# A change to a kernel

A Trainium2 kernel in Tile. Each change is traced through the code before it is run; then its result is given, and at the end why.

## The inputs

From the reference program:

~~~python
D_MODEL = 1024
BATCH = 1
SEQ = 1024
DEPTH = 1
GRID_W = 64
CTX_LEN = 256
EPS = 1e-6
SSD_HEADS = 16
SSD_HEAD_DIM = 64
SSD_INNER = SSD_HEADS * SSD_HEAD_DIM
SSD_GROUPS = 2
SSD_HPG = SSD_HEADS // SSD_GROUPS
SSD_STATE = 128
SSD_CONV = 3
SSD_CHUNK = 128
BC_WIDTH = SSD_GROUPS * SSD_STATE
XBC_WIDTH = SSD_INNER + 2 * BC_WIDTH
DA_HEADS = 4
DA_QK_DIM = 64
DA_V_DIM = 2 * DA_QK_DIM
DA_INNER = DA_HEADS * DA_V_DIM
Q_BLOCK = 128
ROPE_BASE = 10000.0
ROPE_AXIS_DIM = DA_QK_DIM // 2
MIX_WIDTH = SSD_INNER + DA_INNER
SPLITS = (SSD_INNER,
          SSD_INNER + XBC_WIDTH,
          SSD_INNER + XBC_WIDTH + 2 * SSD_HEADS,
          SSD_INNER + XBC_WIDTH + 2 * SSD_HEADS + DA_INNER,
          SSD_INNER + XBC_WIDTH + 2 * SSD_HEADS + 2 * DA_INNER)
IN_WIDTH = SPLITS[-1] + DA_INNER
D_FF = 2816
FFN_CONV = 3
kernel_name = 'hybrid_ssd_diffattn_dit_block'
F32 = jnp.float32
_first_inputs = setup_inputs
~~~

The reference program's inputs, by name, type and shape:

~~~text
x: float32 [1, 1024, 1024]
c: float32 [1, 1024]
ctx: float32 [1, 256, 1024]
c_ctx: float32 [1024]
w_mod: float32 [1, 1024, 6144]
b_mod: float32 [1, 6144]
norm1_g: float32 [1, 1024]
w_in: float32 [1, 1024, 4128]
conv_w: float32 [1, 3, 1536]
conv_b: float32 [1, 1536]
a_log: float32 [1, 2, 16]
dt_bias: float32 [1, 2, 16]
d_skip: float32 [1, 2, 16]
ssd_norm_g: float32 [1, 1024]
lam_q1: float32 [1, 64]
lam_k1: float32 [1, 64]
lam_q2: float32 [1, 64]
lam_k2: float32 [1, 64]
subln_g: float32 [1, 128]
w_out: float32 [1, 1536, 1024]
norm2_g: float32 [1, 1024]
w_up: float32 [1, 1024, 5632]
ffn_conv_w: float32 [1, 3, 2816]
ffn_conv_b: float32 [1, 2816]
w_down: float32 [1, 2816, 1024]
final_g: float32 [1024]
~~~

## The kernel

This version passes the check below. Parts that the changes do not touch are left out, as marked.

~~~python
import math
from contextlib import ExitStack
import numpy as np
import concourse.bass as bass
import concourse.tile as tile
from concourse import mybir
F32 = mybir.dt.float32
F32R = mybir.dt.float32r
AF = mybir.ActivationFunctionType
ALU = mybir.AluOpType
AX = mybir.AxisListType
PSUM = bass.MemoryType.PSUM
DRAM = bass.MemoryType.DRAM
P = 128
D = 1024
KT = D // P
SEQ = 1024
CTX = 256
TOK = SEQ + CTX
NT = TOK // P
CT = CTX // P
NL = SEQ // P
NH = 16
HD = 64
INNER = 1024
NG = 2
NS = 128
DA_H = 4
QK = 64
VD = 128
FF = 2816
NJ = FF // P
EPS = 1e-6
# ... lines 34 to 65 stand in the diff
            kw["space"] = space
        if space is None:
            kw["side"] = side
        if space is DRAM:
            kw.pop("reuse_waits")
        return es.enter_context(self.tc.tile_pool(**kw))
    def stat_pool(self, es, name, bufs):
        p = self.pool(es, name, bufs, space=PSUM)
        return lambda n: p.tile([P, 512], F32, tag="st", name=n)
    def split(self, hi, lo, src, lo_eng=None):
# ... lines 76 to 88 stand in the diff
            self.tc.keep_in_program_order(ins)
        return ins
    def mm(self, out, lhsT, rhs, start=True, stop=True):
        self.pe(self.nc.tensor.matmul(out, lhsT=lhsT, rhs=rhs, start=start, stop=stop))
    def mm3(self, out, lhs, rhs, first, last):
        self.mm(out, lhs[0], rhs[0], first, False)
        self.mm(out, lhs[1], rhs[0], False, False)
        self.mm(out, lhs[0], rhs[1], False, last)
    def dense(self, out, w, xhi, xlo, t0, n):
        kt = w[0].shape[1]
        for k in range(kt):
            self.mm3(out, (w[0][:, k, :], w[1][:, k, :]),
                     (xhi[:, k, t0:t0 + n], xlo[:, k, t0:t0 + n]), k == 0, k == kt - 1)
    def col_sums(self, sp, pp, src):
        *_, part = self.col_sum_steps(sp, pp, src, len(src))
        return part
    def col_sum_steps(self, sp, pp, src, n):
        nc = self.nc
        for i, s in enumerate(src):
            m = s.shape[-1]
            sq = sp.tile([P, 512], F32, name="sq", bufs=self.sq_bufs)
            nc.scalar.activation(sq[:, :m], s, AF.Square)
            yield
            if i == 0:
                ps = pp("cs_ps")
            j = i % 4
            self.pe(nc.tensor.matmul(ps[32 * j:32 * j + 32, :m], lhsT=self.ones[:, :32], rhs=sq[:, :m], start=i < 4,
                                     stop=i >= n - 4, tile_position=(0, 32 * j)))
        part = sp.tile([P, 512], F32, name="part", bufs=1)
        nc.scalar.copy(part[:, :m], ps[:, :m])
        yield part[:, :m]
    def col_rstd(self, sp, pp, part, n_feat, s0=None):
        nc = self.nc
        nb = part.shape[-1] // P
        ps = pp("cr_ps")
        rhs = self.inv32[:, 0:2] if s0 is None else self.gsel
        w = 2 if s0 is None else 4
        for b in range(nb):
            self.mm(ps[:, b * w:b * w + w], part[:, b * P:(b + 1) * P], rhs)
        rs = sp.tile([P, 4, w], F32, name="rcol", bufs=2)
        rs = rs[:, :nb, :]
        ms = ps[:, :nb * w].rearrange("p (b w) -> p b w", w=w)
        if s0 is None:
            nc.scalar.activation(rs, ms, AF.Sqrt, bias=self.eps[:, 0:1], scale=1.0 / n_feat)
        else:
            nc.vector.tensor_tensor(out=rs, in0=s0, in1=s0, op=ALU.mult)
            nc.vector.tensor_scalar_mul(rs, rs, n_feat * EPS)
            nc.vector.tensor_tensor(out=rs, in0=ms, in1=rs, op=ALU.add)
            nc.scalar.activation(rs, rs, AF.Sqrt, scale=1.0 / n_feat)
        nc.vector.reciprocal(out=rs, in_=rs)
        return rs
    def bcast_cols(self, sp, pp, rs, h):
        nc = self.nc
        dg = sp.tile([P, 4, P], F32, name="dg", bufs=self.dg_bufs)
        nb = rs.shape[1]
        for b in range(nb):
            nc.vector.tensor_scalar_mul(dg[:, b, :], self.ident, rs[:, b, h:h + 1])
        ps = pp("bc_ps")
        ps = ps[:, :nb * P]
        self.mm(ps, self.ones, dg[:, :nb, :].rearrange("p b t -> p (b t)"))
        return ps
    def rstd_steps(self, sp, pp, src, n, n_feat, out=None):
        for part in self.col_sum_steps(sp, pp, src, n):
            yield
        rs = self.col_rstd(sp, pp, part, n_feat)
        yield
        bc = self.bcast_cols(sp, pp, rs, 0)
        if out is None:
            out = sp.tile([P, 512], F32, name="rs", bufs=2)
        out = out[:, :bc.shape[-1]]
        self.nc.scalar.copy(out, bc)
        yield out
    def token_rstd(self, sp, pp, src, n_feat):
        *_, out = self.rstd_steps(sp, pp, src, len(src), n_feat)
        return out
    def build(self):
        with ExitStack() as es:
            self.consts(es)
            hw, att, ssd = ExitStack(), ExitStack(), ExitStack()
            self.startup(hw)
            self.wp = self.pool(hw, "wp", side="right")
            with ExitStack() as e:
                self.inproj(e)
            e_pm, e_pa = ExitStack(), ExitStack()
            self.pm = self.pool(e_pm, "pm", 3, space=PSUM)
            self.pa = self.pool(e_pa, "pa", 2, space=PSUM)
            self.pin = True
            at = self.attention(att)
# ... lines 177 to 189 stand in the diff
            debt += fill * gap
            while debt > 0:
                cost = next(filler, None)
                if cost is None:
                    if not drain:
                        return
                    break
                debt -= cost
    def consts(self, es):
        nc, io = self.nc, self.io
        cp = self.cp = self.pool(es, "cp")
        self.dp = self.pool(es, "dp", space=DRAM)
        self.w_raw, self.w_split = 2, 3
        self.sq_bufs = self.dg_bufs = 2
        def ld(name, shape, src=None, eng=None):
            t = cp.tile(shape, F32, name="c_" + name)
            (eng or nc.gpsimd).dma_start(t, io[name] if src is None else src)
            return t
        self.cc = cp.tile([P, KT, 2], F32, name="cc")
        nc.scalar.dma_start(self.cc[:, :, 0], io["c_col"])
        nc.scalar.dma_start(self.cc[:, :, 1], io["cctx_col"])
        self.masks = ld("masks", [P, 3, P], eng=nc.scalar)
# ... lines 212 to 215 left out
        nc.vector.tensor_reduce(out=self.gsel, in_=self.ident.rearrange("p (g r) -> p g r", r=32), axis=AX.X, op=ALU.add)
# ... lines 217 to 231 left out
        bc = lambda n: io[n].broadcast_to([P, 32])
# ... lines 233 to 236 left out
        for i, n in enumerate(("lq1", "lk1", "lq2", "lk2")):
            nc.gpsimd.dma_start(lamv[:, i, :], io[n].broadcast_to([P, QK]))
# ... lines 239 to 245 left out
        self.subg8 = cp.tile([P, 1], F32, name="subg8")
        nc.vector.tensor_scalar_mul(self.subg8, self.subg, 1.0 - LAM_INIT)
        lj = cp.tile([P, 2, QK], F32, name="lj")
        ls = cp.tile([P, 2], F32, name="ls")
        for i in range(2):
            nc.vector.tensor_tensor(out=lj[:, i, :], in0=lamv[:, 2 * i, :], in1=lamv[:, 2 * i + 1, :], op=ALU.mult)
        nc.vector.tensor_reduce(out=ls, in_=lj, axis=AX.X, op=ALU.add)
        nc.scalar.activation(ls, ls, AF.Exp)
        self.nlam = cp.tile([P, 1], F32, name="nlam")
        nc.vector.tensor_sub(self.nlam, ls[:, 1:2], ls[:, 0:1])
        nc.vector.tensor_scalar_add(self.nlam, self.nlam, -LAM_INIT)
        self.sc = cp.tile([P, KT, 2], F32, name="sc")
        nc.scalar.activation(self.sc, self.cc, AF.Silu)
        self.s0 = cp.tile([P, NL, DA_H], F32, name="s0")
# ... lines 260 to 262 left out
        self.vd = self.dp.tile([DA_H, 2, P, NT, VD], F32R, name="vd")
        self.qd = self.dp.tile([2, 4, 2, 2, 32, SEQ], F32R, name="qd")
        self.kd = self.dp.tile([2, 4, 2, 2, 32, TOK], F32R, name="kd")
        self.xtok = self.dp.tile([NT, P, INNER], F32, name="xtok")
        self.btok = self.dp.tile([NT, P, NG * NS], F32, name="btok")
        self.bt = self.dp.tile([NG, P, SEQ], F32, name="bt")
        self.ct = self.dp.tile([NG, P, SEQ], F32, name="ct")
        self.xs = self.dp.tile([KT, P, SEQ], F32, name="xs")
        self.zt = self.dp.tile([KT, P, SEQ], F32, name="zt")
        self.gd = self.dp.tile([NL, NG, P, 8, P], F32, name="gd")
# ... lines 273 to 279 stand in the diff
        self.ead = self.dp.tile([2, P, P], F32, name="ead")
    def startup(self, es):
        nc, io = self.nc, self.io
        self.hlp = self.pool(es, "hl", side="right")
        hl = self.hl = [self.hlp.tile([P, KT, SEQ], F32R, name=f"hl{i}") for i in range(2)]
        self.hc_es = ExitStack()
        hcp = self.pool(self.hc_es, "hc")
        hc = self.hc = [hcp.tile([P, KT, CTX], F32R, name=f"hc{i}") for i in range(2)]
        self.vw_es = ExitStack()
        self.vwp, self.vws = self.pool(self.vw_es, "vwp"), []
        with ExitStack() as e:
            sp = self.pool(e, "st", 2, side="right")
            pp = self.pool(e, "stp", 1, space=PSUM)
            p2 = self.stat_pool(e, "stq", 2)
            xc = sp.tile([P, KT, CTX], F32, bufs=1, name="xc")
            nc.sync.dma_start(xc, io["ctxT"])
            xl = sp.tile([P, KT, SEQ], F32, bufs=1, name="xl")
            for t in range(2):
                for k in range(0, KT, 4):
                    sl = (slice(None), slice(k, k + 4), slice(t * 512, (t + 1) * 512))
                    nc.sync.dma_start(xl[sl], io["xT"][sl])
            parts = ((1, xc, hc, 0, CTX), (0, xl, hl, 0, 512), (0, xl, hl, 512, 512))
            def mod(g):
                pm = pp.tile([P, 256], F32, name="pm")
                nc.vector.memset(pm, 0.0)
                for k in range(KT):
                    wm = sp.tile([P, D], F32, bufs=4, name="wm")
                    nc.sync.dma_start(wm, io["wmA"][g, k])
                    for j in range(4):
                        nc.tensor.matmul(pm[32 * j:32 * j + 2, :], lhsT=self.sc[:, k, :],
# ... lines 310 to 312 left out
                nc.vector.tensor_copy(msb, pm)
# ... lines 314 to 316 left out
                for v in range(2):
# ... lines 318 to 323 left out
                    ks = slice(4 * g, 4 * g + 4)
# ... lines 325 to 345 left out
    def load_v(self, half):
        nc = self.nc
        raw = self.vwp.tile([P, KT, 272], F32, name="vraw", bufs=1)
# ... lines 349 to 377 left out
    def inproj(self, es):
        nc, io, dp = self.nc, self.io, self.dp
        hl, hc = self.hl, self.hc
        es.callback(self.hc_es.close)
        with ExitStack() as e:
# ... lines 383 to 423 left out
            gp = self.pool(e, "gpp")
            with ExitStack() as e2:
# ... lines 426 to 428 left out
                for pair in range(2):
                    for u0, ctx, dst in ((U_K, True, self.kd), (U_Q, False, self.qd)):
                        (ca, la), (cb, lb) = unit(u0 + 2 * pair, ctx), unit(u0 + 2 * pair + 1, ctx)
                        def put(ab, r, t0, n):
                            hi = rp.tile([P, 512], F32R, name="rhi", bufs=3)
                            lo = rp.tile([P, 512], F32R, name="rlo", bufs=3)
# ... lines 435 to 446 left out
                        for t in range(2):
                            sl = slice(t * 512, (t + 1) * 512)
# ... lines 449 to 463 left out
            with ExitStack() as e2:
                cvp = self.pool(e2, "cv", 2)
                def to_tok(u, y):
                    st = cvp.tile([P, NT, P], F32, name="st")
                    for i0 in range(0, NT, 4):
                        n = min(4, NT - i0)
                        pt = pp.tile([P, 4, P], F32, tag="tr", name="ptr")
# ... lines 471 to 510 left out
        self.gate2, self.shift3, self.gate5 = self.modl[:, 0:8], self.modl[:, 8:16], self.modl[:, 24:32]
# ... lines 512 to 514 left out
    def dt_prep(self, pp):
# ... lines 516 to 520 left out
        with ExitStack() as e:
# ... lines 522 to 537 left out
            v.scalar_tensor_tensor(out=dt, in0=t[3], scalar=2.0, in1=dt, op0=ALU.mult, op1=ALU.add)
            self.acum = cp.tile(SH, F32, name="acum")
            da, acum, atot = t[0], self.acum, t[2]
            v.tensor_tensor(out=da, in0=dt, in1=an, op=ALU.mult)
            self.dte = cp.tile(SH, F32, name="dte")
            self.cd = cp.tile(SH, F32, name="cd")
            for d, tri in ((0, self.tri_f), (1, self.tri_b)):
                for lhs, o in ((tri, acum), (self.ones, atot)):
                    ps = pp.tile([P, 512], F32, tag="tr", name="psd")
                    nc.tensor.matmul(ps[:, :160], lhsT=lhs, rhs=da[:, d].rearrange("p t h -> p (t h)"), start=True, stop=True)
                    v.tensor_copy(o[:, d].rearrange("p t h -> p (t h)"), ps[:, :160])
                ps = pp.tile([P, 512], F32, tag="tr", name="psa")
                nc.tensor.matmul(ps[:, :P], lhsT=da[:, d, CT:, :].rearrange("p t h -> p (t h)"), rhs=tri, start=True, stop=True)
                row = tp.tile([P, 2, P], F32, name=f"row{d}")
                v.tensor_scalar_mul(row[:, 0, :], ps[:, :P], -1.0)
# ... lines 553 to 557 left out
            v.tensor_tensor(out=self.dte, in0=self.dte, in1=dt, op=ALU.mult)
            nc.scalar.activation(self.cd, atot, AF.Exp)
    def zproj(self, es):
        nc = self.nc
        zp = self.pool(es, "zp", 2, side="right")
        for u in range(KT):
            w = self.load_w(self.io["wU"][U_Z + u])
            for t in range(2):
                p = self.pm.tile([P, 512], F32, tag="mm", name="pz")
                sl = slice(t * 512, (t + 1) * 512)
                for k in range(KT):
                    self.mm3(p, (w[0][:, k, :], w[1][:, k, :]), (self.hl[0][:, k, sl], self.hl[1][:, k, sl]),
                             k == 0, k == KT - 1)
                    if k < KT - 1:
                        yield 0.65
                zo = zp.tile([P, 512], F32, name="zo")
                nc.scalar.activation(zo, p, AF.Tanh, scale=0.5)
                nc.vector.scalar_tensor_tensor(out=zo, in0=zo, scalar=1.0, in1=p, op0=ALU.add, op1=ALU.mult)
# ... lines 576 to 582 stand in the diff
            pair, hh = divmod(h, 2)
            S, K = [], []
            for c in range(2):
                hc = 2 * hh + c
                s = ap.tile([P, SEQ], F32R, name="S")
                nc.sync.dma_start(r32(s), r32(self.qd[pair, hc].rearrange("a b r t -> (a b r) t")))
                k2 = []
                for part in range(2):
                    kt = ap.tile([P, TOK], F32R, name=f"K{part}")
                    for dup in range(2):
                        nc.sync.dma_start(r32(kt[dup * 64:(dup + 1) * 64, :]),
                                          r32(self.kd[pair, hc, part].rearrange("b r t -> (b r) t")))
                    k2.append(kt)
                S.append(s), K.append(k2)
            v = []
            for s in range(2):
                vt = ap.tile([P, NT, VD], F32R, name=f"V{s}")
                nc.sync.dma_start(r32(vt), r32(self.vd[h, s]))
                v.append(vt)
            return S, K, v
        def scores(n, c, st):
            h, qt = divmod(n, NL)
            S, K, _ = heads[h]
            sc = self.pa.tile([P, TOK], F32, tag="sc", name="sc", bufs=1)
            for o, w in ((0, 512), (512, 512), (1024, 256)):
                for i in range(2):
# ... lines 609 to 623 stand in the diff
            tr = self.pa.tile([P, 4, P], F32, tag="tr", name="tr")
            for i in range(m):
                kt = gi * 4 + i
# ... lines 627 to 633 stand in the diff
            po = self.pa.tile([P, 512], F32, tag="tr", name="po")
            for kt in range(NT):
                g, i = divmod(kt, 4)
                self.mm3(po[:, :256], (v[0][:, kt, :], v[1][:, kt, :]), (wt[g][0][:, i, :], wt[g][1][:, i, :]),
                         kt == 0, kt == NT - 1)
            oo = ap.tile([P, 256], F32, name="oo")
            nc.scalar.copy(oo, po[:, :256])
            nc.sync.dma_start(self.od[h][:, (qt - 1) * P:(qt + 1) * P], oo)
        n_all = DA_H * NL
        wt, done, prev = None, None, None
        for n in range(n_all + 2):
            if n < n_all:
                if n % NL == 0:
                    heads[n // NL] = load_head(n // NL)
                if n == 0:
                    yield n, FIRST_GAP
                st = ap.tile([P, 8], F32, name="stat", bufs=4)
                e0 = scores(n, 0, st)
            if done is not None:
# ... lines 653 to 655 left out
            else:
                long = True
                yield n, 3.3 if n < n_all else 2.0
            if prev is not None:
                m, pst, pex = prev
                w = weigh(m, pst, pex)
            if n < n_all:
                e1 = scores(n, 1, st)
            if prev is not None:
                if m % 2 == 0:
                    wt = [[ap.tile([P, 4, 256], F32R, name=f"wt{s}", bufs=4) for s in range(2)] for _ in range(3)]
                for gi in range(2):
                    transpose(m, w, wt, gi)
                yield n, 1.1 if long else 2.3
                transpose(m, w, wt, 2)
                if m % 2 == 1:
                    done = (m, wt)
# ... lines 673 to 679 stand in the diff
        def load_tok(i):
            xt = sp.tile([P, INNER], F32, name="xt", bufs=3)
            nc.sync.dma_start(xt, self.xtok[i])
            bt = sp.tile([P, NG * NS], F32, name="btk", bufs=3)
            nc.sync.dma_start(bt, self.btok[i])
            return xt, bt
        def h3(t):
            return t.rearrange("p (h d) -> p h d", d=HD)
        def state_prep(d, i, xt):
            xw = sp.tile([P, INNER], F32, name="xw")
            nc.gpsimd.tensor_tensor(out=h3(xw), in0=h3(xt), in1=bc_h(self.dte, d, i), op=ALU.mult)
            return xw
        def state(d, i, prev, xw, bt):
            hn = sp.tile([P, INNER], F32, name="H0" if d == 0 else "hb")
            if prev is not None:
                nc.gpsimd.tensor_tensor(out=h3(hn), in0=h3(prev), in1=bc_h(self.cd, d, i), op=ALU.mult)
            for g in range(NG):
                sl = slice(g * 512, (g + 1) * 512)
# ... lines 698 to 706 stand in the diff
            xw = state_prep(1, i, xt)
            def go():
                self.Hb = state(1, i, self.Hb, xw, bt)
                if i != 1:
                    nc.sync.dma_start(self.hbd[{0: 9}.get(i, i - 1)], self.Hb)
                yield 3.4
            return go
        def fwd(i, tok):
            xt, bt = tok or load_tok(i)
            xw = state_prep(0, i, xt)
            def go():
                self.Hf = state(0, i, self.Hf, xw, bt)
                yield 3.4
            return go
        chunk = {}
        def main(c, g):
            i, cs, ks = c + CT, slice(c * P, (c + 1) * P), slice(4 * g, 4 * g + 4)
            if g == 0:
# ... lines 725 to 731 left out
                ea = sp.tile([P, 2, KT, P], F32, name="ea")
                for d in range(2):
                    src = self.ead[d][c * NH:(c + 1) * NH].rearrange("(q u) l -> u q l", u=2)
                    for u in range(2):
                        nc.sync.dma_start(ea[u * 64:(u + 1) * 64, d], src[u].unsqueeze(0).broadcast_to([64, KT, P]))
                chunk[c] = tok, hb, bl, cl, ea
            tok, hb, bl, cl, ea = chunk[c]
            xt = tok[0]
            xsk = sp.tile([P, 4, P], F32, name="xsk")
            nc.sync.dma_start(xsk, self.xs[ks, :, cs].rearrange("k p t -> p k t"))
            zc = sp.tile([P, 4, P], F32, name="zc")
            nc.sync.dma_start(zc, self.zt[ks, :, cs].rearrange("k p t -> p k t"))
            G = sp.tile([P, 8, P], F32, name="G", bufs=3)
            nc.sync.dma_start(G, self.gd[c, g])
            def go():
                if g == 0:
                    ps = self.pm.tile([P, NG, P], F32, tag="mm", name="scs")
                    for gg in range(NG):
                        self.mm(ps[:, gg, :], bl[:, gg, :], cl[:, gg, :])
                    sc = sp.tile([P, NG, P], F32, name="sc")
# ... lines 752 to 758 stand in the diff
                    po = self.pm.tile([P, 4, P], F32, tag="mm", name="yo")
                    for q in range(4):
                        self.mm(po[:, q, :], st[:, (4 * g + q) * P:(4 * g + q + 1) * P], cl[:, g, :])
                    t = sp.tile([P, 4, P], F32, name=f"t{d}")
                    if d == 0:
# ... lines 764 to 770 stand in the diff
                for q in range(4):
                    for u in range(2):
# ... lines 773 to 779 stand in the diff
                nc.sync.dma_start(self.yd[ks, :, cs].rearrange("k p t -> p k t"), yg)
                yield 1.07
            return go
        self.Hb = self.Hf = None
        units = [(bwd, (i,)) for i in (1, 0, 9, 8, 7, 6, 5, 4, 3)] + [(fwd, (i, None)) for i in (0, 1)]
        for c in range(NL):
            units += [(main, (c, 0)), (main, (c, 1))]
            if c < NL - 1:
                units.append((fwd, (c + CT, c)))
        ready = []
        for n in range(len(units) + 1):
            if n < len(units):
                f, a = units[n]
                if f is fwd and a[1] is not None:
                    a = (a[0], chunk[a[1]][0])
# ... lines 795 to 801 stand in the diff
        yop = self.pool(e_o, "yop", 2)
# ... lines 803 to 839 stand in the diff
                nc.sync.dma_start(y, self.yd[k][:, sls[t]])
                g = self.gs[:, k:k + 1]
                nc.scalar.mul(ys[0][:, k, :], y, g)
                nc.vector.scalar_tensor_tensor(out=ys[1][:, k, :], in0=y, scalar=g, in1=ys[0][:, k, :],
                                               op0=ALU.mult, op1=ALU.subtract)
                yield y
        def y_prep(t, pool, pp):
            ys = [pool.tile([P, KT, 512], F32R, name=f"ys{t}{i}") for i in range(2)]
            for rs in self.rstd_steps(sp, pp, y_parts(t, ys), KT, 4 * INNER):
                yield ys, rs
        def step(gen, n=1):
            r = None
# ... lines 852 to 871 stand in the diff
        e_pm.close()
        pu = self.pool(es, "pu", 8, space=PSUM)
        st = bank = lambda name: pu.tile([P, 512], F32, tag="b", name=name)
        tpool = [self.pool(es, "tp0", 4)]
        wp = self.pool(es, "wu")
        def operand(t):
            return [tpool[t].tile([P, 4, 512], F32R, tag="T", name=f"T{i}") for i in range(2)]
        def raw_w(src):
            raw = wp.tile([P, KT, P], F32, name="wraw", bufs=4)
            raw = raw[:, :src.shape[1], :]
            nc.sync.dma_start(raw, src)
            return raw
        def parts(src, lo_eng=None):
            kt = src.shape[1]
            hi, lo = (wp.tile([P, 4, P], F32R, name=n, bufs=3)[:, :kt, :] for n in ("whi", "wlo"))
            self.split(hi, lo, src, lo_eng or nc.gpsimd)
            return hi, lo
        def product(out, w, T, first, last):
            kt = w[0].shape[1]
            for k in range(kt):
                self.mm3(out, (w[0][:, k, :], w[1][:, k, :]), (T[0][:, k, :], T[1][:, k, :]),
                         first and k == 0, last and k == kt - 1)
        yp = y_prep(1, self.pool(e_ysl, "ysl"), st)
        def mix(t, ysr, each, half=lambda: None):
# ... lines 896 to 902 stand in the diff
                    product(p, parts(raw[:, ks, :]), [y[:, ks, :] for y in ys], c == 0, c == 1)
                    half()
                tmp = sp.tile([P, 512], F32, name="tmp")
                nc.vector.scalar_tensor_tensor(out=tmp, in0=p, scalar=self.gate2[:, dt:dt + 1], in1=rs,
                                               op0=ALU.mult, op1=ALU.mult)
                nc.vector.tensor_tensor(out=x1[:, dt, sls[t]], in0=x1[:, dt, sls[t]], in1=tmp, op=ALU.add)
                nc.sync.dma_start(self.x1d[dt][:, sls[t]], x1[:, dt, sls[t]])
                each(dt)
        def norm2(t, k, rs):
            xk = x1[:, k, sls[t]]
            nc.vector.scalar_tensor_tensor(out=xk, in0=xk, scalar=self.a2[:, k:k + 1], in1=rs,
                                           op0=ALU.mult, op1=ALU.mult)
            nc.scalar.activation(xk, xk, AF.Identity, bias=self.shift3[:, k:k + 1], scale=1.0)
        def split_t(T, k, src, eng):
            self.split(T[0][:, k, :], T[1][:, k, :], src, eng)
        rs1 = wp.tile([P, 512], F32, tag="S", name="rs", bufs=S_BUFS)
        n2 = [self.rstd_steps(sp, st, [x1[:, k, sls[t]] for k in range(KT)], KT, D, rs1 if t else None)
              for t in range(2)]
        got = {}
        def each0(dt):
            step(n2[0])
        def half0():
            got["y"] = step(yp) or got.get("y")
        def each1(dt):
            step(n2[1])
            if dt > 2:
                return
            rs = step(n2[0])
            if dt == 2:
                for T, k0 in ((B11, 0), (B21, 4)):
                    for k in range(4):
                        norm2(0, k0 + k, rs)
                        split_t(T, k, x1[:, k0 + k, sls[0]], nc.gpsimd if k % 2 else nc.vector)
        mix(0, y0, each0, half0)
# ... lines 937 to 945 stand in the diff
                t = wp.tile([P, 4, P], F32, name="S", bufs=S_BUFS)
                nc.gpsimd.tensor_tensor(out=t, in0=in0, in1=in1, op=op)
                return t
            def mul(u, src, T, eng=None):
# ... lines 950 to 961 stand in the diff
                return o
            def p356(u, which):
                if which == 3:
                    u.S1 = u.sums(u.sub(1, 0), u.sub(1, 1), ALU.add)
                    u.S2 = u.sums(u.S1, u.sub(0, 0), ALU.subtract)
                    u.P3 = u.mul(u.sums(u.sub(0, 1), u.S2, ALU.subtract), B22)
                elif which == 5:
                    u.P5 = u.mul(u.S1, T1, nc.vector)
                else:
                    u.P6 = u.mul(u.S2, T2)
            def rest(u, put):
                U2 = u.add("U2", u.P6, u.X)
                put(0, 0, u.P2, u.X)
                U4 = u.add("U4", u.P5, U2)
                U3 = u.add("U3", u.mul(u.sums(u.sub(0, 0), u.sub(1, 0), ALU.subtract), T3), U2)
                put(0, 1, u.P3, U4)
                put(1, 1, u.P5, U3)
                put(1, 0, u.mul(u.sub(1, 1), T4, nc.vector), U3)
        def put_gate(gt):
            def put(i, t, ps, sb):
                nc.vector.tensor_tensor(out=gt[:, i, sls[t]], in0=ps, in1=sb, op=ALU.add)
            return put
        def put_val(us):
            def put(i, t, ps, sb):
                v = vp.tile([P, 512], F32, name="v")
                nc.vector.tensor_tensor(out=v, in0=ps, in1=sb, op=ALU.add)
                o = us[i][:, sls[t]]
# ... lines 989 to 995 stand in the diff
            nc.vector.scalar_tensor_tensor(out=u[:, :SEQ - 1], in0=gate[:, 1:], scalar=self.fcw[:, 2, j:j + 1],
# ... lines 997 to 1003 stand in the diff
        step(n2[1])
        first[1].p1()
# ... lines 1006 to 1011 stand in the diff
        T1, T2, T3, B22, T4 = (operand(1) for _ in range(5))
        b11, b12, b21, b22 = ([x1[:, k0 + k, sls[t]] for k in range(4)] for k0, t in ((0, 0), (0, 1), (4, 0), (4, 1)))
        v, g = nc.vector, nc.gpsimd
        for k in range(4):
            norm2(1, 4 + k, rs)
            split_t(B22, k, b22[k], g)
        for u in first:
# ... lines 1019 to 1023 left out
        for u in first:
# ... lines 1025 to 1029 left out
        for u in first:
            u.p356(6)
        for k in range(4):
            split_t(T3, k, b12[k], g)
            g.tensor_tensor(out=b21[k], in0=b21[k], in1=b22[k], op=ALU.subtract)
            split_t(T4, k, b21[k], g)
        e_x1.close()
# ... lines 1037 to 1050 stand in the diff
                if u is gate:
                    us = [conv(j + i, gt[:, i, :]) for i in range(2)]
            for i in range(2):
                nc.sync.dma_start(self.gf_d[j + i], us[i])
        e_ffn.close()
        fp = self.pool(e_fin, "fin", 2, side="right")
        self.sq_bufs = 2
        nblk = (NJ + 3) // 4
        xs = [[], []]
        fn = [self.rstd_steps(fp, st, iter(xs[t]), KT, D) for t in range(2)]
        def finish(t, rs):
            for k, x in enumerate(xs[t]):
                nc.vector.scalar_tensor_tensor(out=x, in0=x, scalar=self.gf[:, k:k + 1], in1=rs,
                                               op0=ALU.mult, op1=ALU.mult)
                nc.sync.dma_start(io["outT"][k][:, sls[t]], x)
        for t in range(2):
            gs = []
            for b in range(nblk):
                T = operand(0 if b < 2 else 1)
                for k in range(4 * b, min(4 * b + 4, NJ)):
                    f = wp.tile([P, 512], F32, tag="S", name="gst", bufs=S_BUFS)
                    load = nc.sync.dma_start(f, self.gf_d[k][:, sls[t]])
                    self.split(T[0][:, k - 4 * b, :], T[1][:, k - 4 * b, :], f)
                gs.append(T)
            for dt in range(KT):
                x = fp.tile([P, 512], F32, name="xf", bufs=12)
                with self.tc.issue_after(load.ins):
                    nc.sync.dma_start(x, self.x1d[dt][:, sls[t]])
                p = bank("pd")
                for b in range(nblk):
                    if b % 2 == 0:
                        raw = raw_w(io["wD"][dt][:, 4 * b:min(4 * b + 8, NJ), :])
                    w = raw[:, 4 * (b % 2):min(4 * (b % 2) + 4, NJ - 4 * b + 4 * (b % 2)), :]
                    product(p, parts(w), gs[b], b == 0, b == nblk - 1)
                    if b == 0 and dt:
                        step(fn[t])
                    if t and dt == 0 and b < 3:
                        rs = step(fn[0])
# ... lines 1089 to 1158 left out
def kernel(**inputs):
# ... lines 1160 to 1163 left out
    io = {n: nc.dram_tensor(n, a.shape, mybir.dt.from_np(a.dtype), kind="ExternalInput").ap() for n, a in arrays.items()}
    io["outT"] = nc.dram_tensor("outT", (KT, P, SEQ), F32, kind="ExternalOutput").ap()
# ... lines 1166 to 1170 left out
~~~

## The check

Each version is built for the chip and then run in the instruction-level simulator with its race detector on. The run must end, and the outputs must be finite and agree with the reference within bounds. A version can fail by a data race, a semaphore race, a deadlock, NaN or inf, wrong values, a read of memory that it has not written, or a refusal by the build. The simulator fills memory that was never written with NaN and refuses most reads of bytes that still belong to an earlier tile. Tile gives a tile its slot at its first write; tiles of one tag take their slots in the order in which the code first writes them, while other ready work may be reordered; a deadlock over slots is found when the kernel is built. The race detector takes semaphore waits and drains, with what follows from them, as order. Queue order serves between TensorE's matmuls and transposes, except in the row-tile case below; on another engine it does not order a compute instruction's write after an earlier compute instruction's read, whatever the distance. It also counts as data races, when nothing orders them, two engines on one PSUM bank and 32-partition quadrant, reads included; two matmuls from different row tiles of one tiling mode into one bank and quadrant; and two Pool instructions in which different Q7 cores both read or both write the same 16 partitions, the cores being counted from each operand's start partition. A wait on an engine's compute instruction covers its earlier compute instructions. Most reads of SBUF or PSUM bytes last written under another tensor's name are refused, padding included.

## Change 1, to the kernel above

~~~diff
--- before.py
+++ after.py
@@ -34,32 +34,19 @@
 LAM_INIT = 0.8 - 0.6 * math.exp(-0.3 * 0)
 GRID_W = 64
 A_FILL = 0.9
+N_EARLY = 1
 FIRST_GAP = 12.0
-S_BUFS = 6
-Y_STEP0 = 0
-O_STEP = 1.5
-O_FILL = 1.5
-O_LAG = -4.0
-DVE_ORDER = False
+S_BUFS = 4
+U_BUFS = 3
+Y_STEP0 = 4
 B_FILL = 1.0
 U_X, U_B, U_C, U_Z, U_Q, U_K = 0, 8, 10, 12, 20, 24
 def r32(ap):
     return ap.bitcast(F32)
-class InOrder:
-    def __init__(self, tc, eng):
-        self.tc, self.eng, self.on = tc, eng, False
-    def __getattr__(self, name):
-        def call(*args, **kw):
-            ins = getattr(self.eng, name)(*args, **kw)
-            if self.on:
-                self.tc.keep_in_program_order(ins)
-            return ins
-        return call
 class Prog:
     def __init__(self, tc, io, dbg=None):
         self.tc, self.nc, self.io, self.dbg = tc, tc.nc, io, dbg or {}
         self.pin = False
-        self.dve = InOrder(tc, tc.nc.vector)
     def pool(self, es, name, bufs=1, side="left", space=None):
         kw = dict(name=name, bufs=bufs, reuse_waits="tile")
         if space is not None:
@@ -76,13 +63,15 @@
         nc = self.nc
         nc.scalar.copy(hi, src)
         (lo_eng or nc.vector).tensor_tensor(out=lo, in0=src, in1=hi, op=ALU.subtract)
-    def load_w(self, src, kt=KT, w=P, lo_eng=None):
+    def load_w(self, src, kt=KT, w=P, gain=None):
         nc, wp = self.nc, self.wp
         raw = wp.tile([P, kt, w], F32, tag="raw", bufs=self.w_raw, name="w_raw")
         hi = wp.tile([P, kt, w], F32R, tag="hi", bufs=self.w_split, name="w_hi")
         lo = wp.tile([P, kt, w], F32R, tag="lo", bufs=self.w_split, name="w_lo")
         nc.sync.dma_start(raw, src)
-        self.split(hi, lo, raw, lo_eng or nc.gpsimd)
+        if gain is not None:
+            nc.gpsimd.tensor_tensor(out=raw, in0=raw, in1=gain.unsqueeze(2).broadcast_to([P, kt, w]), op=ALU.mult)
+        self.split(hi, lo, raw, nc.gpsimd)
         return hi, lo
     def pe(self, ins):
         if self.pin:
@@ -177,13 +166,17 @@
             z = self.zproj(hw)
             self.run(at, z, A_FILL, False)
             hw.close()
-            self.dve.on = DVE_ORDER
             sd = self.ssd(ssd)
             self.run(at, sd, B_FILL, True)
-            self.dve.on = False
+            self.pin = False
             att.close()
             e_pa.close()
-            self.mixffn(es, sd, ssd, e_pm)
+            def ssd_rest():
+                for _ in sd:
+                    pass
+                ssd.close()
+            with ExitStack() as e:
+                self.mixffn(e, ssd_rest, e_pm)
     def run(self, at, filler, fill, drain):
         debt = 0.0
         for tile_no, gap in at:
@@ -273,7 +266,6 @@
         self.hbd = self.dp.tile([NT, P, INNER], F32, name="hbd")
         self.yd = self.dp.tile([KT, P, SEQ], F32, name="yd")
         self.od = self.dp.tile([DA_H, P, SEQ], F32, name="od")
-        self.x0d = self.dp.tile([KT, P, SEQ], F32, name="x0d")
         self.x1d = self.dp.tile([KT, P, SEQ], F32, name="x1d")
         self.gf_d = self.dp.tile([NJ, P, SEQ], F32, name="gf_d")
         self.atd = self.dp.tile([2, P, P], F32, name="atd")
@@ -576,7 +568,7 @@
                 nc.sync.dma_start(self.zt[u][:, sl], zo)
                 yield 0.65
     def attention(self, es):
-        nc, dve = self.nc, self.dve
+        nc = self.nc
         ap = self.pool(es, "ap", 2)
         heads = {}
         def load_head(h):
@@ -609,15 +601,15 @@
                     self.mm(sc[:, o:o + w], S[c][:, qt * P:(qt + 1) * P], K[c][i][:, o:o + w], i == 0, i == 1)
             et = ap.tile([P, TOK], F32, name="et", bufs=3)
             acc = self.s0[:, qt, h:h + 1] if c == 0 else st[:, 4:5]
-            dve.tensor_reduce(out=st[:, c:c + 1], in_=sc, axis=AX.X, op=ALU.max, negate=True)
+            nc.vector.tensor_reduce(out=st[:, c:c + 1], in_=sc, axis=AX.X, op=ALU.max, negate=True)
             nc.scalar.activation(et, sc, AF.Exp, bias=st[:, c:c + 1], accum_out=acc)
             return et
         def weigh(n, st, ex):
             h, qt = divmod(n, NL)
-            dve.reciprocal(out=st[:, 5:6], in_=st[:, 4:5])
-            dve.scalar_tensor_tensor(out=st[:, 6:7], in0=st[:, 5:6], scalar=self.nlam[:, 0:1],
+            nc.vector.reciprocal(out=st[:, 5:6], in_=st[:, 4:5])
+            nc.vector.scalar_tensor_tensor(out=st[:, 6:7], in0=st[:, 5:6], scalar=self.nlam[:, 0:1],
                                            in1=self.s0[:, qt, h:h + 1], op0=ALU.mult, op1=ALU.mult)
-            dve.scalar_tensor_tensor(out=ex[0], in0=ex[1], scalar=st[:, 6:7], in1=ex[0], op0=ALU.mult, op1=ALU.add)
+            nc.vector.scalar_tensor_tensor(out=ex[0], in0=ex[1], scalar=st[:, 6:7], in1=ex[0], op0=ALU.mult, op1=ALU.add)
             return ex[0]
         def transpose(n, w, wt, gi):
             m = 4 if gi < 2 else 2
@@ -627,7 +619,7 @@
                 self.pe(nc.tensor.transpose(tr[:, i, :], w[:, kt * P:(kt + 1) * P], self.ident))
             qi = n % 2
             hi, lo = (t[:, :m, qi * P:(qi + 1) * P] for t in wt[gi])
-            self.split(hi, lo, tr[:, :m, :], dve)
+            self.split(hi, lo, tr[:, :m, :])
         def values(n, wt):
             h, qt = divmod(n, NL)
             v = heads[h][2]
@@ -673,7 +665,7 @@
                 yield n, 1.1 if long else 2.3
             prev = (n, st, [e0, e1]) if n < n_all else None
     def ssd(self, es):
-        nc, dve = self.nc, self.dve
+        nc = self.nc
         sp = self.pool(es, "sp", 2, side="right")
         def bc_h(t, d, i):
             return t[:, d, i, :].unsqueeze(2).broadcast_to([P, NH, HD])
@@ -698,9 +690,9 @@
                 s = self.pm.tile([P, 512], F32, tag="mm", name="s")
                 self.mm(s, bt[:, g * NS:(g + 1) * NS], xw[:, sl])
                 if prev is None:
-                    dve.tensor_copy(hn[:, sl], s)
+                    nc.vector.tensor_copy(hn[:, sl], s)
                 else:
-                    dve.tensor_tensor(out=hn[:, sl], in0=hn[:, sl], in1=s, op=ALU.add)
+                    nc.vector.tensor_tensor(out=hn[:, sl], in0=hn[:, sl], in1=s, op=ALU.add)
             return hn
         def bwd(i):
             xt, bt = load_tok(i)
@@ -752,7 +744,7 @@
                     nc.scalar.copy(sc, ps)
                     chunk[c, "s"] = sc
                     yield 0.44
-                dve.tensor_tensor(out=G, in0=G, in1=chunk[c, "s"][:, g, :].unsqueeze(1).broadcast_to([P, 8, P]),
+                nc.vector.tensor_tensor(out=G, in0=G, in1=chunk[c, "s"][:, g, :].unsqueeze(1).broadcast_to([P, 8, P]),
                                         op=ALU.mult)
                 ts = []
                 for d, st in ((0, self.Hf), (1, hb)):
@@ -764,7 +756,7 @@
                         nc.scalar.copy(t, po)
                         nc.gpsimd.tensor_tensor(out=t, in0=t, in1=ea[:, d, ks], op=ALU.mult)
                     else:
-                        dve.tensor_tensor(out=t, in0=po, in1=ea[:, d, ks], op=ALU.mult)
+                        nc.vector.tensor_tensor(out=t, in0=po, in1=ea[:, d, ks], op=ALU.mult)
                     ts.append(t)
                     yield 0.87
                 y = self.pm.tile([P, 4, P], F32, tag="mm", name="y")
@@ -773,7 +765,7 @@
                         h = 2 * q + u
                         self.mm(y[u * 64:(u + 1) * 64, q, :], xt[:, (8 * g + h) * HD:(8 * g + h + 1) * HD], G[:, h, :])
                 yg = sp.tile([P, 4, P], F32, name="yg")
-                dve.tensor_tensor(out=yg, in0=y, in1=xsk, op=ALU.add)
+                nc.vector.tensor_tensor(out=yg, in0=y, in1=xsk, op=ALU.add)
                 nc.gpsimd.tensor_tensor(out=ts[0], in0=ts[0], in1=ts[1], op=ALU.add)
                 nc.gpsimd.tensor_tensor(out=yg, in0=yg, in1=ts[0], op=ALU.add)
                 nc.gpsimd.tensor_tensor(out=yg, in0=yg, in1=zc, op=ALU.mult)
@@ -795,7 +787,7 @@
                 ready.append(f(*a))
             if n >= 1:
                 yield from ready.pop(0)()
-    def mixffn(self, es, sd, e_ssd, e_pm):
+    def mixffn(self, es, ssd_rest, e_pm):
         nc, io = self.nc, self.io
         sls = [slice(t * 512, (t + 1) * 512) for t in range(2)]
         e_o, e_p2, e_x1, e_mx, e_ysl, e_ysr, e_ffn, e_fin = (ExitStack() for _ in range(8))
@@ -803,37 +795,22 @@
         op = self.pool(e_o, "mo", 2)
         self.wp, self.w_split = self.pool(e_o, "wo"), 2
         p2 = self.stat_pool(e_p2, "mop", 3)
-        pwp = self.pool(e_p2, "mpw", 2, space=PSUM)
-        def o_part():
-            os = [[op.tile([P, 512], F32, tag="yl", name="o", bufs=2 * DA_H) for h in range(DA_H)] for t in range(2)]
-            for t in range(2):
-                for h in range(DA_H):
-                    nc.sync.dma_start(os[t][h], self.od[h][:, sls[t]])
-            yos = []
-            for t in range(2):
-                yo = [yop.tile([P, DA_H, 512], F32R, name=f"yo{i}") for i in range(2)]
-                for part in self.col_sum_steps(op, p2, os[t], DA_H):
-                    yield O_STEP
-                rc = self.col_rstd(op, p2, part, VD, self.s0[:, 4 * t:4 * t + 4, :])
-                yield O_STEP
-                for h, o in enumerate(os[t]):
-                    bc = self.bcast_cols(op, p2, rc, h)
-                    nc.vector.scalar_tensor_tensor(out=o, in0=o, scalar=self.subg8[:, 0:1], in1=bc,
-                                                   op0=ALU.mult, op1=ALU.mult)
-                    self.split(yo[0][:, h, :], yo[1][:, h, :], o)
-                    yield O_STEP
-                yos.append(yo)
-            for dt in range(KT):
-                wa = self.load_w(io["wO"][dt][:, 8:12, :], kt=4, lo_eng=nc.vector)
-                for t in range(2):
-                    x = op.tile([P, 512], F32, name="x", bufs=4)
-                    nc.sync.dma_start(x, io["xT"][:, dt, sls[t]])
-                    p = pwp.tile([P, 512], F32, name="pw")
-                    self.dense(p, wa, *yos[t], 0, 512)
-                    nc.vector.scalar_tensor_tensor(out=x, in0=p, scalar=self.gate2[:, dt:dt + 1], in1=x,
-                                                   op0=ALU.mult, op1=ALU.add)
-                    nc.sync.dma_start(self.x0d[dt][:, sls[t]], x)
-                    yield 2.56
+        os = [[op.tile([P, 512], F32, tag="yl", name="o", bufs=2 * DA_H) for h in range(DA_H)] for t in range(2)]
+        for t in range(2):
+            for h in range(DA_H):
+                nc.sync.dma_start(os[t][h], self.od[h][:, sls[t]])
+        ssd_rest()
+        x1 = self.pool(e_x1, "x1p", side="right").tile([P, KT, SEQ], F32, name="x1")
+        yos = []
+        for t in range(2):
+            yo = [yop.tile([P, DA_H, 512], F32R, name=f"yo{i}") for i in range(2)]
+            rc = self.col_rstd(op, p2, self.col_sums(op, p2, os[t]), VD, self.s0[:, 4 * t:4 * t + 4, :])
+            for h, o in enumerate(os[t]):
+                bc = self.bcast_cols(op, p2, rc, h)
+                nc.vector.scalar_tensor_tensor(out=o, in0=o, scalar=self.subg8[:, 0:1], in1=bc,
+                                               op0=ALU.mult, op1=ALU.mult)
+                self.split(yo[0][:, h, :], yo[1][:, h, :], o)
+            yos.append(yo)
         def y_parts(t, ys):
             for k in range(KT):
                 y = sp.tile([P, 512], F32, name="yl", bufs=3)
@@ -852,20 +829,21 @@
             for _ in range(n):
                 r = next(gen, r)
             return r
-        o, debt = o_part(), O_LAG
-        for cost in sd:
-            debt += O_FILL * cost
-            while debt > 0:
-                debt -= next(o, debt)
-        e_ssd.close()
-        x1 = self.pool(e_x1, "x1p", side="right").tile([P, KT, SEQ], F32, name="x1")
+        self.pin = True
         sp = self.pool(e_mx, "mx", 2, side="right")
         self.sq_bufs, self.dg_bufs = 3, 1
         ysr = self.pool(e_ysr, "ysr", side="right")
-        yp, y0 = y_prep(0, ysr, p2), None
-        for i, _ in enumerate(o):
-            if i >= Y_STEP0:
-                y0 = step(yp) or y0
+        yp = y_prep(0, ysr, p2)
+        for dt in range(KT):
+            wa = self.load_w(io["wO"][dt][:, 8:12, :], kt=4)
+            nc.sync.dma_start(x1[:, dt, :], io["xT"][:, dt, :])
+            for t in range(2):
+                p = self.pm.tile([P, 512], F32, tag="mm", name="pw")
+                self.dense(p, wa, *yos[t], 0, 512)
+                nc.vector.scalar_tensor_tensor(out=x1[:, dt, sls[t]], in0=p, scalar=self.gate2[:, dt:dt + 1],
+                                               in1=x1[:, dt, sls[t]], op0=ALU.mult, op1=ALU.add)
+                if 2 * dt + t >= Y_STEP0:
+                    y0 = step(yp) or y0
         *_, y0 = [y0] + list(yp)
         e_o.close()
         e_p2.close()
@@ -896,7 +874,6 @@
             ys, rs = ysr
             for dt in range(KT):
                 raw = raw_w(io["wO"][dt][:, 0:8, :])
-                nc.sync.dma_start(x1[:, dt, sls[t]], self.x0d[dt][:, sls[t]])
                 p = bank("pb")
                 for c in range(2):
                     ks = slice(4 * c, 4 * c + 4)
@@ -937,9 +914,11 @@
         B11, B21 = operand(0), operand(0)
         mix(1, got["y"], each1)
         class Unit:
-            def __init__(u, i0):
-                u.A = [raw_w(io["wUp"][i0 + i]) for i in range(2)]
-                u.b = [None] * 4
+            def __init__(u, i0, n=2):
+                u.i0, u.A, u.early = i0, [], False
+                u.load(n)
+            def load(u, n):
+                u.A += [raw_w(io["wUp"][u.i0 + len(u.A) + i]) for i in range(n)]
             def sub(u, i, half):
                 return u.A[i][:, 4 * half:4 * half + 4, :]
             def sums(u, in0, in1, op):
@@ -950,12 +929,15 @@
                 ps = bank("pu")
                 product(ps, parts(src, eng), T, True, True)
                 return ps
-            def p1(u):
+            def p1(u, keep=False):
                 ps = u.mul(u.sub(0, 0), B11)
-                u.X = wp.tile([P, 512], F32, name="X", bufs=2)
+                u.X = ep.tile([P, 512], F32, name="X1", bufs=N_EARLY) if keep else wp.tile([P, 512], F32, name="X", bufs=2)
                 nc.scalar.copy(u.X, ps)
-            def p2(u):
+            def p2(u, keep=False):
                 u.P2 = u.mul(u.sub(0, 1), B21)
+                if keep:
+                    ps, u.P2, u.early = u.P2, ep.tile([P, 512], F32, name="P2", bufs=N_EARLY), True
+                    nc.scalar.copy(u.P2, ps)
             def add(u, name, in0, in1):
                 o = vp.tile([P, 512], F32, name=name)
                 nc.vector.tensor_tensor(out=o, in0=in0, in1=in1, op=ALU.add)
@@ -989,7 +971,7 @@
                 nc.gpsimd.tensor_tensor(out=o, in0=o, in1=v, op=ALU.mult)
             return put
         def conv(j, gate):
-            u = gp.tile([P, SEQ], F32, name="u", bufs=3)
+            u = gp.tile([P, SEQ], F32, name="u", bufs=U_BUFS)
             nc.scalar.activation(u, gate, AF.Identity, bias=self.fcb[:, j:j + 1], scale=self.fcw[:, 1, j:j + 1])
             nc.vector.scalar_tensor_tensor(out=u[:, 1:], in0=gate[:, :SEQ - 1], scalar=self.fcw[:, 0, j:j + 1],
                                            in1=u[:, 1:], op0=ALU.mult, op1=ALU.add)
@@ -997,7 +979,8 @@
                                            in1=u[:, :SEQ - 1], op0=ALU.mult, op1=ALU.add)
             nc.scalar.activation(u, u, AF.Silu)
             return u
-        first = Unit(NJ), Unit(0)
+        early = [Unit(i0, 1) for i0 in (NJ + 2, 2)[:N_EARLY]]
+        first = Unit(NJ, 1), Unit(0, 1)
         first[0].p1()
         step(n2[1])
         first[0].p2()
@@ -1006,6 +989,13 @@
         rs = step(n2[1])
         first[1].p2()
         e_ysl.close()
+        ep = self.pool(es, "ep")
+        for u in early:
+            u.p1(True)
+            u.p2(True)
+            u.A = []
+        for u in first:
+            u.load(1)
         e_ysr.close()
         e_mx.close()
         tpool.append(self.pool(es, "tp1", 10))
@@ -1037,14 +1027,17 @@
         gp = self.pool(e_ffn, "gp", side="right")
         vp = self.pool(e_ffn, "vp", 2, side="right")
         for j in range(0, NJ, 2):
-            gate, val = first if j == 0 else (Unit(NJ + j), Unit(j))
+            gate, val = first if j == 0 else early if j == 2 and N_EARLY == 2 else (Unit(NJ + j), Unit(j))
+            for u in (gate, val):
+                u.load(2 - len(u.A))
             gt = gp.tile([P, 2, SEQ], F32, name="gt")
             us = None
             for u in (gate, val):
                 put = put_gate(gt) if u is gate else put_val(us)
                 if j:
-                    u.p1()
-                    u.p2()
+                    if not u.early:
+                        u.p1()
+                        u.p2()
                     for p in (3, 5, 6):
                         u.p356(p)
                 u.rest(put)
~~~

### Trace

1. Hunks in order.
 - Constants: `N_EARLY = 1`, `S_BUFS` 6 to 4, `U_BUFS = 3`, `Y_STEP0` 0 to 4; `InOrder`, `self.dve` and the `O_*` knobs go.
 - `load_w`: `lo_eng` becomes `gain`.
 - `build`: `self.pin = False` after the second run; `ssd_rest` drains the generator and closes `ssd`.
 - `consts`: `x0d` goes.
 - Attention and ssd: `dve` becomes `nc.vector`.
 - `mixffn` head: `o_part` is unrolled, pool `mpw` goes, `x1p` opens after `ssd_rest()`.
 - O product: `pw` now comes from `self.pm` tag `mm`, and adds into `x1`.
 - `mix`: the `x0d` load goes.
 - `Unit`: staged loads, `keep` copies into pool `ep` (`X1`, `P2`).
 - `conv`: `bufs=U_BUFS`.
 - Tail: `early`, `first` with one raw each, new pool `ep`, pair selection in the loop.

2. `load_w` with `gain=None`: does every caller fit? The printed calls pass `(src)` or `kt=4`, and the GpSimd subtract reads `raw` and `hi` in SBUF, which is legal. `DVE_ORDER` was False, so `InOrder` only forwarded; replacing it by `nc.vector` emits the same instructions. Closed.

3. `build`. `for _ in sd: pass` finishes any units left, then `ssd.close()` frees the right-side `sp` before `x1p` is opened on the right. The `pin` flag is False across `ssd_rest` and the O statistics. Could unpinned matmuls break a sum? Each ssd output slice is one matmul with `start=True, stop=True`. `col_sum_steps` accumulates in four column tiles, `tile_position=(0, 32 * j)`, which are distinct quadrants with the same row position. The Trainium skill's page on PSUM says groups in different quadrants of one bank are independent. Closed.

4. PSUM: `pm` 3 banks plus `mop` 3 banks is 6 of 8, after `e_pa.close()`. `pw` uses `pm` before `e_pm.close()`. Closed.

5. `x1`. `nc.sync.dma_start(x1[:, dt, :], io["xT"][:, dt, :])` writes 1024 columns; each `t` half is then read and rewritten on VectorE. `mix` adds `tmp` to it and stores to `x1d`. So the value x + gate·(attention part) that came through `x0d` is now in `x1` directly. Who else reads `x0d`? No printed line. Closed.

6. `y0` has no initial value. Trip `2*dt+t = 4` is the first to run `y0 = step(yp) or y0`. `y_prep` yields the tuple `ys, rs`, which is truthy, so the right side is not evaluated. The generator gives 8 + 1 + 1 + 1 = 11 items; trips 4 to 15 are 12, and the last gets `None` and keeps `y0`. `*_, y0 = [y0] + list(yp)` ends with the tuple. Closed.

7. Raw weights, tag `wraw`, 4 slots. `early` loads 1, `first` loads 1 + 1, so 3 are live. `u.p1(True)`, `u.p2(True)` read both halves of the early raw, then `first` loads two more: one takes the fourth slot, the other the early one once it is read. Indices: `u.i0 + len(u.A) + i` is i0 on the first load and i0 + 1 on the second, since the list is built before `+=` stores it. Four slots suffice.

8. With `N_EARLY = 1`, `early if j == 2 and N_EARLY == 2` is False, so at j = 2 fresh units `Unit(24), Unit(2)` are made with `n=2`; `u.load(0)` adds nothing. The early `X1` and `P2` are written and never read: wasted work, not wrong values. `ep` is opened on the left after `e_ysl.close()` and before `tp1`, so the stack nests. It adds 2 x 2 KiB and `S` gives back 2 x 2 KiB: no growth.

9. Tag `S`, now 4 slots. Users before the loop: `rs1` (`tag="S"`), and every `u.sums`. `p356(3)` makes three tiles per unit: `u.S1`, `u.S2` and an unnamed difference for P3. `S1` is read again by `u.P5 = u.mul(u.S1, T1, nc.vector)`, `S2` by `u.P6 = u.mul(u.S2, T2)`. Do four slots hold both units of `first`?

10. The order of the phases. Lines 1019-1023 and 1025-1029 are left out, so the calls inside the first two `for u in first:` loops are not printed. What is printed: only B22 is filled before the first loop, and that is all P3 needs; P5 needs T1; and the third loop is `u.p356(6)` for both units. P3 must come before P5 and P6 because it makes S1 and S2. The arrangement that fits is 3 for both, then 5 for both, then 6 for both, with T1 and T2 built in between.

11. By hand, slots a to d:
 - `rs1` takes a (normalises t = 1; needed until `norm2(1, k, rs)` for k 0 to 3).
 - unit 0: S1 in b, S2 in c, difference in d; d is free after `parts` splits it.
 - unit 1: S1 takes d. S2 needs a slot: `rs1` can release a if the remaining `norm2` calls run ahead, and they depend on none of the sums. So S2 takes a.
 - unit 1: the difference needs a fifth place. Live: unit 0 S1 (b), S2 (c), unit 1 S1 (d), S2 (a).

12. Can one be released early? Unit 0's S1 is released by the split inside its P5. That split writes `whi` and `wlo` tiles (`bufs=3`). Tiles of one tag are first written in code order, and unit 1's P3 `whi` comes before unit 0's P5 `whi`. Unit 1's P3 split reads the difference that has no slot. So difference waits for S1's release, S1's release waits for P5's `whi`, P5's `whi` waits for P3's `whi`, and that waits for the difference: a cycle. Unit 0's S2 goes only at P6, and unit 1's S1 and S2 only at its own P5 and P6, so no other slot opens. Reordering other work does not break the cycle.

13. Did 6 suffice? `rs1` 1, S1 and S2 of two units 4, one difference 1: exactly 6, the old constant. With `rs1` gone early the least is 5. Four is below that.

14. The later loop handles one unit at a time: S1, S2, a difference, then in `rest` two more temporaries, with S1 free after P5 and S2 after P6. Four would serve there. `gst` and the final phase also stream. Only the `first` pair overfills the tag.

15. Weighing. Values, PSUM and space close. The riskiest item is `S_BUFS = 4` against four long-lived sums plus the difference. It follows on every schedule if the unseen loops run P3 for both units before any P5, which the printed dependence of P5 on T1 supports. The cycle would be found when the kernel is built. Forecast: a deadlock over the slots of tag `S`.

Verdict before the run: it deadlocks (chance of passing: 17 in 100).

### Result

The version deadlocked.

~~~text
DeadlockException: Deadlock detected!
Tile wraw_9173 (needed by I-9174, InstDMACopy from kernel.py::860) is waiting for a slot of tag 'wraw' (without tag= or offset=, a tile's tag is its name) of pool 'wu' (bufs=4); all of that tag's slots are held by wraw_8711, wraw_8713, wraw_8848, wraw_8850.
Tile S_8910 (needed by I-8911, InstTensorTensor from kernel.py::926) is waiting for a slot of tag 'S' (without tag= or offset=, a tile's tag is its name) of pool 'wu' (bufs=4); all of that tag's slots are held by S_8883, S_8885, S_8906, S_8908.
If the tiles on a line above must be live at the same time, raise bufs= for their tag or give some of them another tag.
  line 1159, in kernel: with tile.TileContext(nc, schedule_with_timeline_sim=True) as tc:
~~~

## Trying a fix

Steps 11 to 13 found it. `S_8910` is unit 1's difference; `S_8883`, `S_8885`, `S_8906`, `S_8908` are both units' S1 and S2 in the four slots. `wraw_9173` waits behind four raws still held by `first`. `S_BUFS` must be five, step 13's least.

~~~diff
--- before.py
+++ after.py
@@ -37,5 +37,5 @@
 N_EARLY = 1
 FIRST_GAP = 12.0
-S_BUFS = 4
+S_BUFS = 5
 U_BUFS = 3
 Y_STEP0 = 4
~~~

Four sums and one difference fit once `rs1` is gone, and the message shows it gone. After P3, P5 and P6 free the sums, `rest` frees the raws. Space is the new risk: with `ep`, the last phase comes to about 194 KiB above `cp`, against about 196 KiB in the mix phase of the passing kernel with six slots. Six slots would reach that. A fault behind the deadlock remains possible, but the trace closes the rest. Chance of passing: 85 in 100.

The patched version passed the check.

The run confirms that five slots of tag `S` are enough for the build and the check; the patched version was not run on a chip. The patch cures the fault and gives back one of the two slots that the change removed. "`S_BUFS` must be five" is too strict: at least five are needed. That the holders are both units' sums rests on left-out loops. The space totals were estimates; the run shows only that the tiles fit.

## Why change 1 failed

The rule comes from the message: a tile waits while all slots of its tag are held, and tiles of one tag that must live together need as many `bufs`, or some of them need another tag. A count of bare use is not enough, because a release can wait for a split that the written order of `whi` puts later. Before the change the same lines stood under `S_BUFS = 6`, which left room for the sums, the difference and `rs1` together.

On a chip. The build stops while the instructions are being ordered, so no program exists and nothing reaches a chip.

The trace in hindsight. The forecast was right. Steps 11 and 12 decided it, and step 13's least of five held in the patched version.

Step 14 is false in "then in `rest` two more temporaries": `rest` calls `u.sums` once, for the T3 product, so it writes one tile of tag `S`. `U2`, `U3` and `U4` come from pool `vp`, and the T4 product takes `u.sub(1, 1)` directly. The forecast did not rest on that count.

Steps 10 and 12 rested on left-out loops; the result supports P3 for both units before P5. Step 7's "Four slots suffice" holds: the patched version leaves tag `wraw` at 4 and passes, so the `wraw` line was a consequence.

To carry over. When a change lowers `bufs` of a shared tag, count the tiles that outlive their step across all units processed together, plus the temporary written next, before accepting the new number.
